# A change to a kernel

A Trainium2 kernel in Tile for eight cores. Each change is traced through the code before it is run; then its result is given, and at the end why.

## The inputs

From the reference program:

~~~python
D_MODEL = 1024
BATCH = 1
SEQ = 1024
DEPTH = 1
D_MIX = D_MODEL
NSA_HEADS = 8
NSA_KV_HEADS = 2
NSA_HEAD_DIM = 64
NSA_WIDTH = NSA_HEADS * NSA_HEAD_DIM
NSA_KV_WIDTH = NSA_KV_HEADS * NSA_HEAD_DIM
CMP_LEN = 32
CMP_STRIDE = 16
CMP_HIDDEN = 2 * NSA_HEAD_DIM
SLC_BLOCK = 64
SLC_TOPN = 16
WINDOW = 512
Q_BLOCK = 128
HG_HEADS = 4
HG_KEY_DIM = 128
HG_VAL_DIM = 128
HG_WIDTH = HG_HEADS * HG_VAL_DIM
HG_CHUNK = 64
ROPE_THETA = 500000.0
ROT_DIM = NSA_HEAD_DIM // 4
D_FF = 4 * D_MODEL
EPS = 1e-6
NEG = -1e30
IN_SPLITS = (NSA_WIDTH, NSA_KV_WIDTH, NSA_KV_WIDTH, NSA_KV_WIDTH, NSA_KV_WIDTH,
             NSA_KV_WIDTH, NSA_KV_WIDTH, NSA_HEADS * 3,
             HG_HEADS * HG_KEY_DIM, HG_HEADS * HG_KEY_DIM, HG_WIDTH, HG_WIDTH)
D_IN = sum(IN_SPLITS)
kernel_name = 'hymba_nsa_hgrn2_block'
_drawn_inputs = setup_float32
def setup_float32(seed: int = 0) -> dict:
    key = jax.random.key(0)
    ks = jax.random.split(key, 18)
    f32 = jnp.float32
    def w(k, shape, fan_in):
        return jax.random.normal(k, shape, f32) * fan_in ** -0.5
    def gain(k, shape):
        return 1.0 + 0.02 * jax.random.normal(k, shape, f32)
    L = DEPTH
    return {
        'x': jax.random.normal(ks[0], (BATCH, SEQ, D_MODEL), f32),
        'attn_norm': gain(ks[1], (L, D_MODEL)),
        'w_in': w(ks[2], (L, D_MODEL, D_IN), D_MODEL),
        'q_norm': gain(ks[3], (L, NSA_HEAD_DIM)),
        'k_norm': gain(ks[4], (L, NSA_HEAD_DIM)),
        'cmp_pe_k': 0.02 * jax.random.normal(ks[5], (L, CMP_LEN, NSA_HEAD_DIM), f32),
        'cmp_w1_k': w(ks[6], (L, CMP_LEN * NSA_HEAD_DIM, CMP_HIDDEN), CMP_LEN * NSA_HEAD_DIM),
        'cmp_w2_k': w(ks[7], (L, CMP_HIDDEN, NSA_HEAD_DIM), CMP_HIDDEN),
        'cmp_pe_v': 0.02 * jax.random.normal(ks[8], (L, CMP_LEN, NSA_HEAD_DIM), f32),
        'cmp_w1_v': w(ks[9], (L, CMP_LEN * NSA_HEAD_DIM, CMP_HIDDEN), CMP_LEN * NSA_HEAD_DIM),
        'cmp_w2_v': w(ks[10], (L, CMP_HIDDEN, NSA_HEAD_DIM), CMP_HIDDEN),
        'nsa_out_norm': gain(ks[11], (L, NSA_WIDTH)),
        'hgrn_lb': 0.5 * jax.random.normal(ks[12], (L + 1, HG_HEADS * HG_KEY_DIM), f32),
        'hgrn_out_norm': gain(ks[13], (L, HG_VAL_DIM)),
        'w_out': w(ks[14], (L, D_MIX, D_MODEL), D_MIX),
        'mlp_norm': gain(ks[15], (L, D_MODEL)),
        'w_mlp_in': w(ks[16], (L, D_MODEL, D_FF), D_MODEL),
        'w_mlp_out': w(ks[17], (L, D_FF, D_MODEL), D_FF),
    }
def setup_float32(seed=0):
    import zlib
    import numpy as np
    out = dict(_drawn_inputs(seed))
    spreads = {}
    factors = {'attn_norm': 3.052,
     'q_norm': 7.249,
     'k_norm': 8.0,
     'cmp_pe_k': 47.903,
     'nsa_out_norm': 36.96,
     'hgrn_out_norm': 7.829,
     'mlp_norm': 11.148,
     'cmp_pe_v': 8.0}
    for name, (base, spread) in spreads.items():
        noise = np.random.default_rng([zlib.crc32(name.encode()), seed]).standard_normal(out[name].shape)
        drawn = base * np.exp(spread * noise) if base else spread * noise
        out[name] = __import__('jax').numpy.asarray(drawn.astype(out[name].dtype))
    for name, factor in factors.items():
        out[name] = (out[name] * factor).astype(out[name].dtype)
    return out
def setup_inputs():
    return {k: jnp.asarray(v).astype(jnp.bfloat16) for k, v in setup_float32(0).items()}
~~~

## The kernel

This version passes the check below. Parts that the changes do not touch are left out, as marked.

~~~python
import numpy as np
import ml_dtypes
import concourse.bass as bass
import concourse.tile as tile
from concourse import mybir
F32 = mybir.dt.float32
F16 = mybir.dt.float16
BF = mybir.dt.bfloat16
U8 = mybir.dt.uint8
ALU = mybir.AluOpType
AF = mybir.ActivationFunctionType
AX = mybir.AxisListType
P = 128
S = 1024
D = 1024
NEG = -1e30
EPS = 1e-6
RG = [list(range(8))]
def input_shard_spec():
    return {}
def _consts():
    i = np.arange(128)
    ident = np.eye(128, dtype=np.float32)
    causal = np.where(i[None, :] > i[:, None], NEG, 0.0)
    causal_t = causal.T.copy()
    far = np.where(i[None, :] <= i[:, None], NEG, 0.0)
    far_t = far.T.copy()
# ... lines 28 to 33 left out
    cb = np.concatenate([ident, causal, causal_t, far, far_t], axis=1).astype(ml_dtypes.bfloat16)
# ... lines 35 to 49 left out
def kernel(tc, ins, outs):
# ... lines 51 to 54 left out
    k.cb_d = nc.inline_tensor(cb_np, name="cb")
# ... lines 56 to 58 left out
    k.pid = pid = nc.partition_id()
    k.wv = ins["w_in"][0].rearrange("(kt p) n -> p kt n", p=P)
    persist = tc.sbuf_pool(name="persist", bufs=1)
    pp = persist.__enter__()
    k.cb = pp.tile([P, 640], BF, name="cbt")
    k.ident = pp.tile([P, P], F16, name="ident16")
    k.y_send = pp.tile([P, 8, 256], F16, name="y_send")
    y_recv = pp.tile([P, 8, 256], F16, name="y_recv")
    k.xown = pp.tile([P, D], BF, name="xown")
    k.wout = pp.tile([P, 8, D], BF, name="wout")
    k.w1 = pp.tile([P, 8, 4096], BF, name="w1")
    k.g_attn = pp.tile([P, 8], BF, name="g_attn")
    k.g_attn32 = pp.tile([P, 8], F32, name="g_attn32")
    k.g_mlp = pp.tile([P, 8], BF, name="g_mlp")
    k.g_no = pp.tile([P, 4], BF, name="g_no")
    k.eps = pp.tile([P, 1], F32, name="epst")
# ... lines 75 to 83 left out
    persist.__exit__(None, None, None)
def _load_rows(k):
    nc, ins = k.nc, k.ins
    nc.sync.dma_start(out=k.xown[:], in_=ins["x"][0, bass.ds(k.pid * P, P), :])
    nc.sync.dma_start(out=k.g_mlp[:], in_=ins["mlp_norm"][0].rearrange("(kt p) -> p kt", p=P))
    nc.sync.dma_start(out=k.g_no[:], in_=ins["nsa_out_norm"][0].rearrange("(kt p) -> p kt", p=P))
    nc.sync.dma_start(out=k.wout[:], in_=ins["w_out"][0].rearrange("(kt p) n -> p kt n", p=P))
    w1v = ins["w_mlp_in"][0].rearrange("(kt p) n -> p kt n", p=P)
    for q in range(3):
        nc.sync.dma_start(out=k.w1[:, :, q * 1024:(q + 1) * 1024], in_=w1v[:, :, q * 1024:(q + 1) * 1024])
def _load_w1_last(k):
    w1v = k.ins["w_mlp_in"][0].rearrange("(kt p) n -> p kt n", p=P)
    k.nc.sync.dma_start(out=k.w1[:, :, 3072:4096], in_=w1v[:, :, 3072:4096])
def _rope(nc, eng, zg, r1, r2, ct, st):
    a, n = zg.shape[1], zg.shape[2]
    eng.tensor_tensor(out=r1, in0=zg[:, :, :, 0:16], in1=ct.unsqueeze(2).to_broadcast([P, a, n, 16]), op=ALU.mult)
    eng.tensor_tensor(out=r2[:, :, :, 0:8], in0=zg[:, :, :, 8:16], in1=st[:, :, 0:8].unsqueeze(2).to_broadcast([P, a, n, 8]), op=ALU.mult)
    eng.tensor_tensor(out=r2[:, :, :, 8:16], in0=zg[:, :, :, 0:8], in1=st[:, :, 8:16].unsqueeze(2).to_broadcast([P, a, n, 8]), op=ALU.mult)
    eng.tensor_tensor(out=zg[:, :, :, 0:16], in0=r1, in1=r2, op=ALU.add)
def _nsa(k):
    tc, nc, ins, wv, ident = k.tc, k.nc, k.ins, k.wv, k.ident
    pid = k.pid % 4
    grp = pid // 2
    nc.scalar.preload_act_table_set("natural_log_exp_and_others")
    with tc.sbuf_pool(name="nsa", bufs=1) as sp, tc.sbuf_pool(name="nsaw", bufs=2) as sw:
        wl = k.w1[:, :, 3072:3072 + 390]
        wg = sp.tile([P, 8, 390], F16, name="wg")
        xT = sp.tile([P, 8, S], BF, name="xT")
        x = ins["x"][0]
        nc.gpsimd.dma_start(out=k.g_attn[:], in_=ins["attn_norm"][0].rearrange("(kt p) -> p kt", p=P))
        nc.gpsimd.dma_start(out=wl[:, :, 384:390], in_=wv[:, :, bass.ds(pid * 6 + 1280, 6)])
        nc.scalar.dma_start(out=wl[:, :, 0:128], in_=wv[:, :, bass.ds(pid * 128, 128)])
        for dst, src in ((128, 2), (192, 4), (256, 3), (320, 5)):
            nc.scalar.dma_start(out=wl[:, :, dst:dst + 64], in_=wv[:, :, bass.ds(grp * 64 + (512 + 128 * src), 64)])
        for kt in range(8):
            nc.sync.dma_start_transpose(out=xT[:, kt, :], in_=x[:, kt * P:(kt + 1) * P])
        cf = sp.tile([P, 256], F32, name="cf_t")
        nc.sync.dma_start(out=k.cb[:], in_=k.cb_d[:])
        nc.sync.dma_start(out=cf[:], in_=k.cf_d[:])
        gqk = sp.tile([P, 2, 64], BF, name="gqk")
        nc.sync.dma_start(out=gqk[:, 0, :], in_=ins["q_norm"][0].partition_broadcast(P))
        nc.sync.dma_start(out=gqk[:, 1, :], in_=ins["k_norm"][0].partition_broadcast(P))
        _load_rows(k)
        identb = k.cb[:, 0:128]
        causal, causal_t, far, far_t = (k.cb[:, 128 * j:128 * (j + 1)] for j in range(1, 5))
        ctab = cf[:, 0:128].rearrange("p (r e) -> p r e", e=16)
        stab = cf[:, 128:256].rearrange("p (r e) -> p r e", e=16)
        ones = sp.tile([P, 512], BF, name="ones1")
        QA = sp.tile([P, 2, 2, S], F16, name="QA")
        TK = sp.tile([P, 2, S], F16, name="TK")
        V3 = sp.tile([P, 8, 2, 65], F16, name="V3")
        gt = sp.tile([P, 8, 4], F32, name="gt")
        nc.vector.memset(k.eps[:], EPS)
        nc.vector.memset(ones[:], 1.0)
        nc.vector.memset(QA[64:128, :, :, :], 0.0)
        nc.vector.memset(TK[64:128, :, :], 1.0)
        nc.gpsimd.memset(V3[:, :, :, 64:65], 1.0)
        nc.gpsimd.memset(k.y_send[:, :, 128:256], 0.0)
        nc.vector.tensor_copy(out=k.g_attn32[:], in_=k.g_attn[:])
        for kt in range(8):
            nc.vector.tensor_scalar(out=wg[:, kt, :], in0=wl[:, kt, :], scalar1=k.g_attn32[:, kt:kt + 1], scalar2=None, op0=ALU.mult)
        _load_w1_last(k)
        nc.vector.tensor_copy(out=ident[:], in_=identb)
        gB = sp.tile([P, 4, 64], F16, name="gB")
        nc.vector.tensor_scalar(out=gB[:, 0:2, :], in0=gqk[:, 0:1, :].to_broadcast([P, 2, 64]), scalar1=0.125, scalar2=None, op0=ALU.mult)
        nc.vector.tensor_copy(out=gB[:, 2:4, :], in_=gqk[:, 1:2, :].to_broadcast([P, 2, 64]))
        r8 = sp.tile([P, 8], F32, name="r8")
        e8 = sp.tile([P, 8], F32, name="e8")
        zg_all = sp.tile([P, 8, 4, 64], F16, name="zg_all")
        with tc.psum_pool(name="ps_n", bufs=1) as ps:
            seq = [0]
            def bank(nm, n, shape, dt=F32):
                seq[0] += 1
                return ps.tile(list(shape), dt, name=f"{nm}_{seq[0]}", offset=2048 * n)
            z = [bank("z", rt, (P, 512)) for rt in range(8)]
            for _ in range(11):
                nc.tensor.matmul(z[7][:], ones[:, 0:128], ones[:], start=True, stop=True, skip_group_check=True)
            xsqs = []
            for g in range(2):
                for kt in range(8):
                    if g == 0:
                        xsq = sw.tile([P, S], BF, name=f"xsq{kt}", bufs=1)
                        nc.scalar.activation(out=xsq[:], in_=xT[:, kt, :], func=AF.Square)
                        xsqs.append(xsq)
                    for rt in range(g * 4, g * 4 + 4):
                        ts = slice(rt * P, (rt + 1) * P)
                        nc.tensor.matmul(z[rt][:, 0:390], xT[:, kt, ts], wg[:, kt, :], start=(kt == 0), stop=(kt == 7), skip_group_check=True)
                    for rt in range(g * 4, g * 4 + 4):
                        ts = slice(rt * P, (rt + 1) * P)
                        nc.tensor.matmul(z[rt][:, 390:391], xsqs[kt][:, ts], ones[:, 0:1], start=False, stop=(kt == 7), skip_group_check=True)
            def norm(rt):
                zz = z[rt]
                nc.scalar.activation(out=r8[:, rt:rt + 1], in_=zz[:, 390:391], func=AF.Ln, scale=1.0 / D, bias=k.eps[:])
                nc.scalar.activation(out=r8[:, rt:rt + 1], in_=r8[:, rt:rt + 1], func=AF.Exp, scale=-0.5)
                nc.vector.tensor_scalar(out=e8[:, rt:rt + 1], in0=zz[:, 390:391], scalar1=EPS / D, scalar2=EPS * EPS, op0=ALU.mult, op1=ALU.add)
                sq = sw.tile([P, 4, 64], F32, tag="sq")
                ss = sw.tile([P, 4], F32, tag="ss")
                rr = sw.tile([P, 4], F32, tag="rr")
                zg = zg_all[:, rt:rt + 1]
                nc.scalar.activation(out=sq[:], in_=zz[:, 0:256].rearrange("p (a b) -> p a b", a=4), func=AF.Square)
                nc.vector.tensor_reduce(out=ss[:], in_=sq[:], axis=AX.X, op=ALU.add)
                nc.scalar.activation(out=rr[:], in_=ss[:], func=AF.Ln, scale=1.0 / 64, bias=e8[:, rt:rt + 1])
                nc.scalar.activation(out=rr[:], in_=rr[:], func=AF.Exp, scale=-0.5)
                nc.vector.tensor_tensor(out=zg[:, 0], in0=zz[:, 0:256].rearrange("p (a b) -> p a b", a=4),
                                        in1=rr[:].unsqueeze(2).to_broadcast([P, 4, 64]), op=ALU.mult)
                nc.scalar.activation(out=V3[:, rt, :, 0:64], in_=zz[:, 256:384].rearrange("p (a b) -> p a b", a=2), func=AF.Copy, scale=r8[:, rt:rt + 1])
                nc.vector.tensor_scalar(out=gt[:, rt, :].rearrange("p (h b) -> p h b", h=2),
                                        in0=zz[:, 384:390].rearrange("p (h b) -> p h b", h=2)[:, :, 1:3],
                                        scalar1=r8[:, rt:rt + 1], scalar2=-80.0, op0=ALU.mult, op1=ALU.max)
                nc.vector.tensor_tensor(out=zg[:, 0], in0=zg[:, 0], in1=gB[:], op=ALU.mult)
            def rope(r0, r1_, eng):
                n = r1_ - r0
                t1 = sw.tile([P, n, 4, 16], F32, tag="r1")
                t2 = sw.tile([P, n, 4, 16], F32, tag="r2")
                _rope(nc, eng, zg_all[:, r0:r1_], t1[:], t2[:], ctab[:, r0:r1_, :], stab[:, r0:r1_, :])
            rot = {"sn": 0, "st": 0}
            def qkv(rt):
                ts = slice(rt * P, (rt + 1) * P)
                pT = bank("pT", rt, (64, 4, P), F16)
                for j in range(4):
                    nc.tensor.transpose(out=pT[:, j, :], in_=zg_all[:, rt, j, :], identity=ident[:])
                nc.vector.tensor_copy(out=QA[0:64, :, :, ts], in_=pT[:, 0:2, :].unsqueeze(1).to_broadcast([64, 2, 2, P]))
                nc.scalar.copy(out=TK[0:64, :, ts], in_=pT[:, 2:4, :])
            def attn(rt, late):
                ts = slice(rt * P, (rt + 1) * P)
                O = bank("O", 3, (P, 4, 65))
                for b in range(2):
                    k0 = 0 if b == 0 else max(0, rt - 4)
                    nb = rt + 1 - k0
                    nch = (nb + 3) // 4
                    nm = sw.tile([P, 3, 2], F32, tag="nm", bufs=4)
                    for ci in range(nch):
                        c0, c1 = ci * 4, min(nb, ci * 4 + 4)
                        last = c1 == nb
                        fm = b == 1 and rt >= 4 and ci == 0
                        Sn = bank("Sn", (0, 4)[rot["sn"] % 2] if late else 0, (P, 2, 512))
                        rot["sn"] += 1
                        for h in range(2):
                            nc.tensor.matmul(Sn[:, h, 0:(c1 - c0) * P], QA[:, b, h, ts], TK[:, b, (k0 + c0) * P:(k0 + c1) * P],
                                             start=True, stop=not (last or fm))
                            if fm:
                                nc.tensor.matmul(Sn[:, h, 0:P], identb, far, start=False, stop=not last)
                            if last:
                                nc.tensor.matmul(Sn[:, h, (c1 - c0 - 1) * P:(c1 - c0) * P], identb, causal, start=False, stop=True)
                        nc.vector.tensor_reduce(out=nm[:, ci, :], in_=Sn[:, :, 0:(c1 - c0) * P], axis=AX.X, op=ALU.max, negate=True)
                    mx = nm[:, 0, :]
                    if nch == 2:
                        nc.vector.tensor_tensor(out=nm[:, 2, :], in0=nm[:, 0, :], in1=nm[:, 1, :], op=ALU.min)
                        mx = nm[:, 2, :]
                    for half, eng in ((0, nc.vector), (1, nc.gpsimd)):
                        hs = slice(half * 64, half * 64 + 64)
                        eng.tensor_tensor(out=QA[64:128, b, :, rt * P + half * 64:rt * P + half * 64 + 64],
                                          in0=ident[hs, hs].unsqueeze(1).to_broadcast([64, 2, 64]),
                                          in1=mx[hs, :].unsqueeze(2).to_broadcast([64, 2, 64]), op=ALU.mult)
                    for h in range(2):
                        PT = sw.tile([P, 8, P], F16, tag="PT", bufs=3)
                        for c0 in range(0, nb, 4):
                            c1 = min(nb, c0 + 4)
                            ST = bank("ST", (2, 6, 7)[rot["st"] % 3] if late else 2, (P, 4, P))
                            rot["st"] += 1
                            for kb in range(c0, c1):
                                mk = causal_t if kb == nb - 1 else (far_t if (b == 1 and rt >= 4 and kb == 0) else None)
                                nc.tensor.matmul(ST[:, kb - c0, :], TK[:, b, (k0 + kb) * P:(k0 + kb + 1) * P], QA[:, b, h, ts],
                                                 start=True, stop=mk is None)
                                if mk is not None:
                                    nc.tensor.matmul(ST[:, kb - c0, :], identb, mk, start=False, stop=True)
                            nc.scalar.activation(out=PT[:, c0:c1, :], in_=ST[:, 0:c1 - c0, :], func=AF.Exp)
                        for kb in range(nb):
                            nc.tensor.matmul(O[:, h * 2 + b, :], PT[:, kb, :], V3[:, k0 + kb, b, :], start=(kb == 0), stop=(kb == nb - 1))
                eg = sw.tile([P, 4], F32, tag="eg")
                co = sw.tile([P, 4], F32, tag="co")
                om = sw.tile([P, 4, 64], F32, tag="om")
                nc.scalar.activation(out=eg[:], in_=gt[:, rt, :], func=AF.Exp, scale=-1.0)
                nc.vector.scalar_tensor_tensor(out=co[:].unsqueeze(2), in0=eg[:].unsqueeze(2), scalar=1.0, in1=O[:, :, 64:65], op0=ALU.add, op1=ALU.mult)
                nc.vector.reciprocal(out=co[:], in_=co[:])
                nc.vector.tensor_tensor(out=om[:], in0=O[:, :, 0:64], in1=co[:].unsqueeze(2).to_broadcast([P, 4, 64]), op=ALU.mult)
                omv = om[:].rearrange("p (h b) d -> p h b d", h=2)
                nc.gpsimd.tensor_tensor(out=k.y_send[:, rt, 0:128].rearrange("p (h d) -> p h d", h=2), in0=omv[:, :, 0, :], in1=omv[:, :, 1, :], op=ALU.add)
            for rt in range(4):
                norm(rt)
                if rt < 2:
                    rope(rt, rt + 1, nc.vector)
                    qkv(rt)
            rope(2, 4, nc.gpsimd)
            qkv(2)
            qkv(3)
            attn(0, False)
            attn(1, False)
            for rt in range(4, 8):
                norm(rt)
            rope(4, 6, nc.gpsimd)
            rope(6, 8, nc.gpsimd)
            for rt in range(4, 8):
                qkv(rt)
            for rt in (3, 4, 5, 6, 7, 2):
                attn(rt, True)
def _hgrn(k):
    tc, nc, ins, wv, ident = k.tc, k.nc, k.ins, k.wv, k.ident
    hd = k.pid % 4
    grp = hd // 2
    nc.scalar.preload_act_table_set("natural_log_exp_and_others")
    with tc.sbuf_pool(name="hg", bufs=1) as sp, tc.sbuf_pool(name="hgw", bufs=2) as sw:
        wls = [k.w1[:, :, 3072 + 256 * j:3072 + 256 * j + 262] for j in range(3)]
        wg = sp.tile([P, 8, 774], F16, name="wgh")
        xT = sp.tile([P, 8, S], BF, name="xTh")
        x = ins["x"][0]
        nc.gpsimd.dma_start(out=k.g_attn[:], in_=ins["attn_norm"][0].rearrange("(kt p) -> p kt", p=P))
        for a in range(2):
            nc.scalar.dma_start(out=wls[0][:, :, a * P:(a + 1) * P], in_=wv[:, :, bass.ds(hd * P + (1304 + 512 * a), P)])
        for kt in range(8):
            nc.sync.dma_start_transpose(out=xT[:, kt, :], in_=x[:, kt * P:(kt + 1) * P])
        for j, off in ((0, 1304 + 1024), (1, 1304 + 1536)):
            nc.sync.dma_start(out=wls[1][:, :, j * P:(j + 1) * P], in_=wv[:, :, bass.ds(hd * P + off, P)])
# ... lines 297 to 300 left out
        lbt = sp.tile([P, 2], BF, name="lbt")
        for j in range(2):
            nc.sync.dma_start(out=lbt[:, j:j + 1], in_=ins["hgrn_lb"][j:j + 1, bass.ds(hd * P, P)].rearrange("a p -> p a"))
        go = sp.tile([P, P], BF, name="go")
        nc.sync.dma_start(out=go[:], in_=ins["hgrn_out_norm"][0].partition_broadcast(P))
        nc.sync.dma_start(out=k.cb[:], in_=k.cb_d[:])
        lm = sp.tile([P, 7, 64], U8, name="lm_t")
        nc.sync.dma_start(out=lm[:].rearrange("p a b -> p (a b)"), in_=k.lm_d[:])
        cf = sp.tile([P, 256], F32, name="cf_h")
        nc.sync.dma_start(out=cf[:], in_=k.cf_d[:])
        gqk = sp.tile([P, 2, 64], BF, name="gqkh")
        nc.sync.dma_start(out=gqk[:, 0, :], in_=ins["q_norm"][0].partition_broadcast(P))
        nc.sync.dma_start(out=gqk[:, 1, :], in_=ins["k_norm"][0].partition_broadcast(P))
        w1c = sp.tile([P, 2, 16, 128], BF, name="w1c")
        nc.sync.dma_start(out=w1c[:, 0], in_=ins["cmp_w1_k"][0].rearrange("(j p) n -> p j n", p=P))
        nc.sync.dma_start(out=w1c[:, 1], in_=ins["cmp_w1_v"][0].rearrange("(j p) n -> p j n", p=P))
        w2c = sp.tile([P, 2, 64], BF, name="w2c")
        nc.sync.dma_start(out=w2c[:, 0, :], in_=ins["cmp_w2_k"][0])
        nc.sync.dma_start(out=w2c[:, 1, :], in_=ins["cmp_w2_v"][0])
        pe = sp.tile([P, 2, 16], BF, name="pe")
        nc.sync.dma_start(out=pe[:, 0, :], in_=ins["cmp_pe_k"][0].rearrange("(j a) d -> (a d) j", a=2))
        nc.sync.dma_start(out=pe[:, 1, :], in_=ins["cmp_pe_v"][0].rearrange("(j a) d -> (a d) j", a=2))
        cm = sp.tile([P, 1536], BF, name="cm_t")
# ... lines 324 to 326 left out
        identb = k.cb[:, 0:128]
        ctab = cf[:, 0:128].rearrange("p (r e) -> p r e", e=16)
        stab = cf[:, 128:256].rearrange("p (r e) -> p r e", e=16)
        mh = sp.tile([P, 64], F32, name="mhalf")
        ones = sp.tile([P, 512], BF, name="onesb")
        avg = sp.tile([P, 1], F32, name="avg")
        QC = sp.tile([P, 2, S], F16, name="QC")
        TC = sp.tile([P, 2, S], F16, name="TC")
        kcA = sp.tile([P, P], F16, name="kcA")
        vcA = sp.tile([P, 65], F16, name="vcA")
# ... lines 337 to 347 left out
        for j, (c0, c1) in enumerate(((0, 256), (256, 512), (512, 774))):
# ... lines 349 to 352 left out
        gB = sp.tile([P, 3, 64], F16, name="gBh")
        nc.vector.tensor_scalar(out=gB[:, 0:2, :], in0=gqk[:, 0:1, :].to_broadcast([P, 2, 64]), scalar1=0.125, scalar2=None, op0=ALU.mult)
        nc.vector.tensor_copy(out=gB[:, 2:3, :], in_=gqk[:, 1:2, :])
        th = sp.tile([P, 6], F32, name="lbth")
        tot = sp.tile([P, 2048], F16, name="tot")
        Q0 = sp.tile([P, S], F16, name="Q0")
        Qb = sp.tile([P, S], F16, name="Qb")
        K0 = sp.tile([P, S], F16, name="K0")
        Kb = sp.tile([P, S], F16, name="Kb")
        VG = sp.tile([P, 8, 2 * P], F16, name="VG")
        V = VG[:, :, 0:P]
        GU = sp.tile([P, 8, P], F16, name="GU")
        G = sp.tile([P, 8, P], F32, name="G")
        SG = sp.tile([P, 8, P], F16, name="SG")
        one = sp.tile([P, 1], F32, name="one")
        nc.vector.memset(one[:], 1.0)
        AT = sp.tile([P, 8, P], F16, name="AT")
        rb = sp.tile([P, S], F32, name="rb")
        r8 = sp.tile([P, 8], F32, name="r8h")
        rh8 = sp.tile([P, 8], F32, name="rh8")
        gt = sp.tile([P, 8, 6], F32, name="gth")
        zc = sp.tile([P, 8, 262], F16, name="zc")
        sqc = sp.tile([P, 8, 3, 64], BF, name="sqc")
        zg_all = sp.tile([P, 8, 3, 64], F16, name="zgh")
        Pc = sp.tile([P, 2, S], F16, name="Pc")
        ST = sp.tile([P, 4, P], F32, name="St")
        S16 = sp.tile([P, 8, P], F16, name="S16")
        KN = sp.tile([P, 8, P], F16, name="KN")
        tc32 = sp.tile([P, 8], F32, name="tc32")
        ssum = sp.tile([P, 8], F32, name="ssum")
        rr8 = sp.tile([P, 8], F32, name="rrh")
        with tc.psum_pool(name="ps_h", bufs=1) as ps:
            seq = [0]
            rot = {"pl": [0, [0, 1]], "f1": [0, [2, 3]], "f2": [0, [6, 7]], "f3": [0, [4, 5]]}
            def at(nm, n, shape=(P, 512), dt=F32):
                seq[0] += 1
                return ps.tile(list(shape), dt, name=f"{nm}_{seq[0]}", offset=2048 * n)
            def bank(tag, shape=(P, 512), dt=F32):
                r = rot[tag]
                r[0] += 1
                return at(tag, r[1][r[0] % 2], shape, dt)
# ... lines 394 to 399 left out
            for kt in range(8):
                xsq = sw.tile([P, S], BF, tag="xsq")
# ... lines 402 to 419 left out
            for n in range(2):
                sl = slice(n * 512, (n + 1) * 512)
                uf = sw.tile([P, 512], F32, tag="u", bufs=3, name="uf")
# ... lines 423 to 426 left out
                uq = sw.tile([P, 512], F32, tag="u", bufs=3, name="uq")
                t2 = sw.tile([P, 512], F32, tag="u", bufs=3, name="t2")
# ... lines 429 to 442 left out
            for t in tanhs:
                tc.add_manual_dep(pre.ins, t.ins.name, order)
            def after_pre(i):
                tc.add_manual_dep(i.ins, pre.ins.name, order)
            def vg(rp):
                pv = bank("f1", (P, 2, 256))
                for a in range(2):
                    rt = rp * 2 + a
                    for kt in range(8):
                        nc.tensor.matmul(pv[:, a, :], xT[:, kt, rt * P:(rt + 1) * P], wg[:, kt, 2 * P:4 * P], start=(kt == 0), stop=(kt == 7))
                for a in range(2):
                    rt = rp * 2 + a
                    nc.scalar.activation(out=VG[:, rt, :], in_=pv[:, a, :], func=AF.Copy, scale=r8[:, rt:rt + 1])
            def cproj(rt):
                zz = bank("f2")
                for kt in range(8):
                    nc.tensor.matmul(zz[:, 0:262], xT[:, kt, rt * P:(rt + 1) * P], wg[:, kt, 512:774], start=(kt == 0), stop=(kt == 7))
                nc.scalar.activation(out=zc[:, rt, :], in_=zz[:, 0:262], func=AF.Copy, scale=r8[:, rt:rt + 1])
                nc.scalar.activation(out=sqc[:, rt], in_=zz[:, 0:192].rearrange("p (a b) -> p a b", a=3), func=AF.Square, scale=r8[:, rt:rt + 1])
            def cnorm(g):
# ... lines 463 to 465 left out
                ss = sw.tile([P, 6], F32, tag="ss")
# ... lines 467 to 472 left out
                r1 = sw.tile([P, 2, 3, 16], F32, tag="r1")
                r2 = sw.tile([P, 2, 3, 16], F32, tag="r2")
# ... lines 475 to 483 left out
            def compress(b):
# ... lines 485 to 490 left out
                bias = sw.tile([P, 2], F32, tag="bias")
                tht = sw.tile([P, 63], F32, tag="tht")
                zz = sw.tile([P, 63], F32, tag="zzc")
                hdn = sw.tile([P, 63], F16, tag="hdn")
# ... lines 495 to 508 left out
            def cattn(h):
# ... lines 510 to 513 left out
                nm = sw.tile([P, 8], F32, tag="nmc")
# ... lines 515 to 527 left out
            def cout():
                eg = sw.tile([P, 8, 2], F32, tag="egc")
                nc.scalar.activation(out=eg[:], in_=gt[:].rearrange("p r (h b) -> p r h b", b=3)[:, :, :, 0], func=AF.Exp, scale=-1.0)
                for q in range(4):
                    O = bank("f2", (P, 2, 2, 65))
# ... lines 533 to 536 left out
                    co = sw.tile([P, 2, 2], F32, tag="coc")
# ... lines 538 to 540 left out
                    nc.vector.tensor_tensor(out=k.y_send[:, q * 2:q * 2 + 2, 128:256].rearrange("p a (h d) -> p a h d", h=2),
                                            in0=O[:, :, :, 0:64], in1=co[:].unsqueeze(3).to_broadcast([P, 2, 2, 64]), op=ALU.mult)
            def level(l, n):
                base = sum(S >> i for i in range(l))
                m = 1 << l
# ... lines 546 to 609 left out
            for n in range(2):
# ... lines 611 to 615 left out
                sq = sw.tile([P, 4, P], F32, tag="u", bufs=3, name="sqo")
# ... lines 617 to 625 left out
def _rows(k, y_recv, out):
    tc, nc, ins, ident = k.tc, k.nc, k.ins, k.ident
    identb = k.cb[:, 0:128]
    with tc.sbuf_pool(name="rows", bufs=1, reuse_waits="tile") as rp, tc.psum_pool(name="ps_r", bufs=2) as ps:
        w2 = rp.tile([P, 32, D], BF, name="w2")
# ... lines 631 to 638 left out
        junk = rp.tile([P, D], F16, name="junk_r")
        ss = rp.tile([P, 4], F32, name="ss_r")
        r = rp.tile([P, 4], F32, name="r_r")
        yn = rp.tile([P, 4, P], F16, name="yn")
        yT = rp.tile([P, 8, P], F16, name="yT")
        t1 = rp.tile([P, D], F32, name="t1")
        x1 = rp.tile([P, D], F32, name="x1")
        x1b = rp.tile([P, D], BF, name="x1b")
        h2T = rp.tile([P, 8, P], BF, name="h2T")
        hid = rp.tile([P, 32, P], BF, name="hid")
        fin = rp.tile([P, 4, 256], BF, name="fin")
        allo = rp.tile([P, 4, 8, 256], BF, name="allo")
        wu = rp.tile([P, 512], BF, name="wu")
        nc.vector.memset(wu[:], 1.0)
        pw = ps.tile([P, 512], F32, tag="po0", name="pw")
        for _ in range(16):
            nc.tensor.matmul(pw[:], wu[:, 0:P], wu[:], start=True, stop=True)
        pth = ps.tile([P, 4, P], F16, tag="pt")
# ... lines 657 to 660 left out
        ptn = ps.tile([P, 4, P], F16, tag="pt")
# ... lines 662 to 668 left out
        for part in (1, 0):
            for n in range(2):
                po = ps.tile([P, 512], F32, tag=f"po{part}", name=f"po{part}{n}")
# ... lines 672 to 678 left out
                else:
                    nc.vector.scalar_tensor_tensor(out=x1b[:, sl], in0=po[:], scalar=r[:, 0:1], in1=t1[:, sl], op0=ALU.mult, op1=ALU.add)
                    nc.vector.scalar_tensor_tensor(out=x1[:, sl], in0=po[:], scalar=r[:, 0:1], in1=t1[:, sl], op0=ALU.mult, op1=ALU.add)
                    pt2 = ps.tile([P, 4, P], BF, tag="pt")
# ... lines 683 to 690 left out
        for hg in range(8):
            ph = ps.tile([P, 4, P], F32, tag=f"po{hg % 2}", name="ph")
# ... lines 693 to 696 left out
            rl = rp.tile([P, 4, P], F32, tag=f"rl{hg % 2}")
# ... lines 698 to 700 left out
        for n in range(4):
            po = ps.tile([P, 256], F32, tag="pm")
# ... lines 703 to 712 left out
~~~

## The check

Each version is built for the chip and then run in the instruction-level simulator with its race detector on. The run must end, and the outputs must be finite and agree with the reference within bounds. A version can fail by a data race, a semaphore race, a deadlock, NaN or inf, wrong values, a read of memory that it has not written, or a refusal by the build. The simulator fills memory that was never written with NaN and refuses most reads of bytes that still belong to an earlier tile. Tile gives a tile its slot at its first write; tiles of one tag take their slots in the order in which the code first writes them, while other ready work may be reordered; a deadlock over slots is found when the kernel is built.

## Change 1, to the kernel above

~~~diff
--- before.py
+++ after.py
@@ -106,17 +106,23 @@
     grp = pid // 2
     nc.scalar.preload_act_table_set("natural_log_exp_and_others")
     with tc.sbuf_pool(name="nsa", bufs=1) as sp, tc.sbuf_pool(name="nsaw", bufs=2) as sw:
-        wl = k.w1[:, :, 3072:3072 + 390]
+        wq = k.w1[:, :, 3072:3200]
+        wkv = k.w1[:, :, 3200:3736]
         wg = sp.tile([P, 8, 390], F16, name="wg")
         xT = sp.tile([P, 8, S], BF, name="xT")
         x = ins["x"][0]
+        def load_x(kt):
+            nc.sync.dma_start_transpose(out=xT[:, kt, :], in_=x[:, kt * P:(kt + 1) * P])
+        def load_kv(h):
+            nc.sync.dma_start(out=wkv[:, h * 4:h * 4 + 4, :], in_=wv[:, h * 4:h * 4 + 4, 768:1304])
         nc.gpsimd.dma_start(out=k.g_attn[:], in_=ins["attn_norm"][0].rearrange("(kt p) -> p kt", p=P))
-        nc.gpsimd.dma_start(out=wl[:, :, 384:390], in_=wv[:, :, bass.ds(pid * 6 + 1280, 6)])
-        nc.scalar.dma_start(out=wl[:, :, 0:128], in_=wv[:, :, bass.ds(pid * 128, 128)])
-        for dst, src in ((128, 2), (192, 4), (256, 3), (320, 5)):
-            nc.scalar.dma_start(out=wl[:, :, dst:dst + 64], in_=wv[:, :, bass.ds(grp * 64 + (512 + 128 * src), 64)])
-        for kt in range(8):
-            nc.sync.dma_start_transpose(out=xT[:, kt, :], in_=x[:, kt * P:(kt + 1) * P])
+        load_kv(0)
+        nc.scalar.dma_start(out=wq, in_=wv[:, :, bass.ds(pid * 128, 128)])
+        load_x(0)
+        load_x(1)
+        load_kv(1)
+        for kt in range(2, 8):
+            load_x(kt)
         cf = sp.tile([P, 256], F32, name="cf_t")
         nc.sync.dma_start(out=k.cb[:], in_=k.cb_d[:])
         nc.sync.dma_start(out=cf[:], in_=k.cf_d[:])
@@ -133,15 +139,22 @@
         TK = sp.tile([P, 2, S], F16, name="TK")
         V3 = sp.tile([P, 8, 2, 65], F16, name="V3")
         gt = sp.tile([P, 8, 4], F32, name="gt")
+        eg = sp.tile([P, 8, 4], F32, name="eg")
+        nc.vector.memset(ones[:], 1.0)
         nc.vector.memset(k.eps[:], EPS)
-        nc.vector.memset(ones[:], 1.0)
-        nc.vector.memset(QA[64:128, :, :, :], 0.0)
-        nc.vector.memset(TK[64:128, :, :], 1.0)
+        nc.vector.tensor_copy(out=k.g_attn32[:], in_=k.g_attn[:])
+        kv5 = wkv[:, :, 0:512].rearrange("p kt (b t g d) -> p kt b t g d", b=2, t=2, g=2)
+        for kt in range(8):
+            gk = k.g_attn32[:, kt:kt + 1]
+            for t in range(2):
+                nc.vector.tensor_scalar(out=wg[:, kt, 128 + 128 * t:256 + 128 * t].rearrange("p (b g d) -> p b g d", b=2, g=1),
+                                        in0=kv5[:, kt, :, t, bass.ds(grp, 1), :], scalar1=gk, scalar2=None, op0=ALU.mult)
+            nc.vector.tensor_scalar(out=wg[:, kt, 384:390], in0=wkv[:, kt, bass.ds(pid * 6 + 512, 6)], scalar1=gk, scalar2=None, op0=ALU.mult)
+            nc.vector.tensor_scalar(out=wg[:, kt, 0:128], in0=wq[:, kt, :], scalar1=gk, scalar2=None, op0=ALU.mult)
+        nc.gpsimd.memset(QA[64:128, :, :, :], 0.0)
+        nc.gpsimd.memset(TK[64:128, :, :], 1.0)
         nc.gpsimd.memset(V3[:, :, :, 64:65], 1.0)
         nc.gpsimd.memset(k.y_send[:, :, 128:256], 0.0)
-        nc.vector.tensor_copy(out=k.g_attn32[:], in_=k.g_attn[:])
-        for kt in range(8):
-            nc.vector.tensor_scalar(out=wg[:, kt, :], in0=wl[:, kt, :], scalar1=k.g_attn32[:, kt:kt + 1], scalar2=None, op0=ALU.mult)
         _load_w1_last(k)
         nc.vector.tensor_copy(out=ident[:], in_=identb)
         gB = sp.tile([P, 4, 64], F16, name="gB")
@@ -156,41 +169,46 @@
                 seq[0] += 1
                 return ps.tile(list(shape), dt, name=f"{nm}_{seq[0]}", offset=2048 * n)
             z = [bank("z", rt, (P, 512)) for rt in range(8)]
-            for _ in range(11):
+            for _ in range(13):
                 nc.tensor.matmul(z[7][:], ones[:, 0:128], ones[:], start=True, stop=True, skip_group_check=True)
             xsqs = []
+            for kt in range(8):
+                xsq = sw.tile([P, S], BF, name=f"xsq{kt}", bufs=1)
+                nc.scalar.activation(out=xsq[:], in_=xT[:, kt, :], func=AF.Square)
+                xsqs.append(xsq)
+            def proj(kt, g):
+                for rt in range(g * 4, g * 4 + 4):
+                    ts = slice(rt * P, (rt + 1) * P)
+                    nc.tensor.matmul(z[rt][:, 0:390], xT[:, kt, ts], wg[:, kt, :], start=(kt == 0), stop=(kt == 7), skip_group_check=True)
+                for rt in range(g * 4, g * 4 + 4):
+                    ts = slice(rt * P, (rt + 1) * P)
+                    nc.tensor.matmul(z[rt][:, 390:391], xsqs[kt][:, ts], ones[:, 0:1], start=False, stop=(kt == 7), skip_group_check=True)
+            for kt in range(4):
+                proj(kt, 0)
+                proj(kt, 1)
             for g in range(2):
-                for kt in range(8):
-                    if g == 0:
-                        xsq = sw.tile([P, S], BF, name=f"xsq{kt}", bufs=1)
-                        nc.scalar.activation(out=xsq[:], in_=xT[:, kt, :], func=AF.Square)
-                        xsqs.append(xsq)
-                    for rt in range(g * 4, g * 4 + 4):
-                        ts = slice(rt * P, (rt + 1) * P)
-                        nc.tensor.matmul(z[rt][:, 0:390], xT[:, kt, ts], wg[:, kt, :], start=(kt == 0), stop=(kt == 7), skip_group_check=True)
-                    for rt in range(g * 4, g * 4 + 4):
-                        ts = slice(rt * P, (rt + 1) * P)
-                        nc.tensor.matmul(z[rt][:, 390:391], xsqs[kt][:, ts], ones[:, 0:1], start=False, stop=(kt == 7), skip_group_check=True)
+                for kt in range(4, 8):
+                    proj(kt, g)
             def norm(rt):
                 zz = z[rt]
-                nc.scalar.activation(out=r8[:, rt:rt + 1], in_=zz[:, 390:391], func=AF.Ln, scale=1.0 / D, bias=k.eps[:])
-                nc.scalar.activation(out=r8[:, rt:rt + 1], in_=r8[:, rt:rt + 1], func=AF.Exp, scale=-0.5)
-                nc.vector.tensor_scalar(out=e8[:, rt:rt + 1], in0=zz[:, 390:391], scalar1=EPS / D, scalar2=EPS * EPS, op0=ALU.mult, op1=ALU.add)
                 sq = sw.tile([P, 4, 64], F32, tag="sq")
                 ss = sw.tile([P, 4], F32, tag="ss")
                 rr = sw.tile([P, 4], F32, tag="rr")
                 zg = zg_all[:, rt:rt + 1]
                 nc.scalar.activation(out=sq[:], in_=zz[:, 0:256].rearrange("p (a b) -> p a b", a=4), func=AF.Square)
+                nc.vector.tensor_scalar(out=e8[:, rt:rt + 1], in0=zz[:, 390:391], scalar1=EPS / D, scalar2=EPS * EPS, op0=ALU.mult, op1=ALU.add)
                 nc.vector.tensor_reduce(out=ss[:], in_=sq[:], axis=AX.X, op=ALU.add)
                 nc.scalar.activation(out=rr[:], in_=ss[:], func=AF.Ln, scale=1.0 / 64, bias=e8[:, rt:rt + 1])
                 nc.scalar.activation(out=rr[:], in_=rr[:], func=AF.Exp, scale=-0.5)
                 nc.vector.tensor_tensor(out=zg[:, 0], in0=zz[:, 0:256].rearrange("p (a b) -> p a b", a=4),
                                         in1=rr[:].unsqueeze(2).to_broadcast([P, 4, 64]), op=ALU.mult)
+                (nc.vector if rt < 4 else nc.gpsimd).tensor_tensor(out=zg[:, 0], in0=zg[:, 0], in1=gB[:], op=ALU.mult)
+                nc.scalar.activation(out=r8[:, rt:rt + 1], in_=zz[:, 390:391], func=AF.Ln, scale=1.0 / D, bias=k.eps[:])
+                nc.scalar.activation(out=r8[:, rt:rt + 1], in_=r8[:, rt:rt + 1], func=AF.Exp, scale=-0.5)
                 nc.scalar.activation(out=V3[:, rt, :, 0:64], in_=zz[:, 256:384].rearrange("p (a b) -> p a b", a=2), func=AF.Copy, scale=r8[:, rt:rt + 1])
                 nc.vector.tensor_scalar(out=gt[:, rt, :].rearrange("p (h b) -> p h b", h=2),
                                         in0=zz[:, 384:390].rearrange("p (h b) -> p h b", h=2)[:, :, 1:3],
                                         scalar1=r8[:, rt:rt + 1], scalar2=-80.0, op0=ALU.mult, op1=ALU.max)
-                nc.vector.tensor_tensor(out=zg[:, 0], in0=zg[:, 0], in1=gB[:], op=ALU.mult)
             def rope(r0, r1_, eng):
                 n = r1_ - r0
                 t1 = sw.tile([P, n, 4, 16], F32, tag="r1")
@@ -202,81 +220,148 @@
                 pT = bank("pT", rt, (64, 4, P), F16)
                 for j in range(4):
                     nc.tensor.transpose(out=pT[:, j, :], in_=zg_all[:, rt, j, :], identity=ident[:])
-                nc.vector.tensor_copy(out=QA[0:64, :, :, ts], in_=pT[:, 0:2, :].unsqueeze(1).to_broadcast([64, 2, 2, P]))
                 nc.scalar.copy(out=TK[0:64, :, ts], in_=pT[:, 2:4, :])
-            def attn(rt, late):
+                if rt < 2:
+                    nc.vector.tensor_copy(out=QA[0:64, :, :, ts], in_=pT[:, 0:2, :].unsqueeze(1).to_broadcast([64, 2, 2, P]))
+                else:
+                    nc.vector.tensor_copy(out=QA[0:64, 0, :, ts], in_=pT[:, 0:2, :])
+                    nc.gpsimd.tensor_copy(out=QA[0:64, 1, :, ts], in_=QA[0:64, 0, :, ts])
+            Os = {}
+            def unit(rt, lanes, late, final):
                 ts = slice(rt * P, (rt + 1) * P)
-                O = bank("O", 3, (P, 4, 65))
-                for b in range(2):
-                    k0 = 0 if b == 0 else max(0, rt - 4)
-                    nb = rt + 1 - k0
-                    nch = (nb + 3) // 4
-                    nm = sw.tile([P, 3, 2], F32, tag="nm", bufs=4)
-                    for ci in range(nch):
-                        c0, c1 = ci * 4, min(nb, ci * 4 + 4)
-                        last = c1 == nb
-                        fm = b == 1 and rt >= 4 and ci == 0
-                        Sn = bank("Sn", (0, 4)[rot["sn"] % 2] if late else 0, (P, 2, 512))
-                        rot["sn"] += 1
-                        for h in range(2):
-                            nc.tensor.matmul(Sn[:, h, 0:(c1 - c0) * P], QA[:, b, h, ts], TK[:, b, (k0 + c0) * P:(k0 + c1) * P],
-                                             start=True, stop=not (last or fm))
-                            if fm:
-                                nc.tensor.matmul(Sn[:, h, 0:P], identb, far, start=False, stop=not last)
-                            if last:
-                                nc.tensor.matmul(Sn[:, h, (c1 - c0 - 1) * P:(c1 - c0) * P], identb, causal, start=False, stop=True)
-                        nc.vector.tensor_reduce(out=nm[:, ci, :], in_=Sn[:, :, 0:(c1 - c0) * P], axis=AX.X, op=ALU.max, negate=True)
-                    mx = nm[:, 0, :]
+                L = len(lanes)
+                b0 = lanes[0][0]
+                one_b = all(b == b0 for b, h in lanes)
+                k0 = max(0, rt - 4) if (one_b and b0 == 1) else 0
+                nb = rt + 1 - k0
+                far_on = one_b and b0 == 1 and rt >= 4
+                per = 4 if one_b else nb
+                nch = (nb + per - 1) // per
+                nm = sw.tile([P, 3, 4], F32, tag="nm", bufs=4)
+                A = []
+                def chunk(ci):
+                    c0, c1 = ci * per, min(nb, ci * per + per)
+                    last = c1 == nb
+                    fm = far_on and ci == 0
+                    Sn = bank("Sn", (0, 4)[rot["sn"] % 2] if late else 0, (P, L, 1024 // L))
+                    rot["sn"] += 1
+                    for j, (b, h) in enumerate(lanes):
+                        nc.tensor.matmul(Sn[:, j, 0:(c1 - c0) * P], QA[:, b, h, ts], TK[:, b, (k0 + c0) * P:(k0 + c1) * P],
+                                         start=True, stop=not (last or fm), skip_group_check=True)
+                        if fm:
+                            nc.tensor.matmul(Sn[:, j, 0:P], identb, far, start=False, stop=not last, skip_group_check=True)
+                        if last:
+                            nc.tensor.matmul(Sn[:, j, (c1 - c0 - 1) * P:(c1 - c0) * P], identb, causal, start=False, stop=True, skip_group_check=True)
+                    nc.vector.tensor_reduce(out=nm[:, ci, 0:L], in_=Sn[:, :, 0:(c1 - c0) * P], axis=AX.X, op=ALU.max, negate=True)
+                for ci in range(nch):
+                    A.append(lambda ci=ci: chunk(ci))
+                def diag():
+                    mx = nm[:, 0, 0:L]
                     if nch == 2:
-                        nc.vector.tensor_tensor(out=nm[:, 2, :], in0=nm[:, 0, :], in1=nm[:, 1, :], op=ALU.min)
-                        mx = nm[:, 2, :]
+                        nc.vector.tensor_tensor(out=nm[:, 2, 0:L], in0=nm[:, 0, 0:L], in1=nm[:, 1, 0:L], op=ALU.min)
+                        mx = nm[:, 2, 0:L]
                     for half, eng in ((0, nc.vector), (1, nc.gpsimd)):
                         hs = slice(half * 64, half * 64 + 64)
-                        eng.tensor_tensor(out=QA[64:128, b, :, rt * P + half * 64:rt * P + half * 64 + 64],
-                                          in0=ident[hs, hs].unsqueeze(1).to_broadcast([64, 2, 64]),
-                                          in1=mx[hs, :].unsqueeze(2).to_broadcast([64, 2, 64]), op=ALU.mult)
-                    for h in range(2):
-                        PT = sw.tile([P, 8, P], F16, tag="PT", bufs=3)
-                        for c0 in range(0, nb, 4):
-                            c1 = min(nb, c0 + 4)
-                            ST = bank("ST", (2, 6, 7)[rot["st"] % 3] if late else 2, (P, 4, P))
-                            rot["st"] += 1
-                            for kb in range(c0, c1):
-                                mk = causal_t if kb == nb - 1 else (far_t if (b == 1 and rt >= 4 and kb == 0) else None)
-                                nc.tensor.matmul(ST[:, kb - c0, :], TK[:, b, (k0 + kb) * P:(k0 + kb + 1) * P], QA[:, b, h, ts],
-                                                 start=True, stop=mk is None)
-                                if mk is not None:
-                                    nc.tensor.matmul(ST[:, kb - c0, :], identb, mk, start=False, stop=True)
-                            nc.scalar.activation(out=PT[:, c0:c1, :], in_=ST[:, 0:c1 - c0, :], func=AF.Exp)
-                        for kb in range(nb):
-                            nc.tensor.matmul(O[:, h * 2 + b, :], PT[:, kb, :], V3[:, k0 + kb, b, :], start=(kb == 0), stop=(kb == nb - 1))
-                eg = sw.tile([P, 4], F32, tag="eg")
+                        qs = slice(rt * P + half * 64, rt * P + half * 64 + 64)
+                        if one_b:
+                            dst = QA[64:128, b0, :, qs]
+                        else:
+                            dst = QA[64:128, :, :, qs].rearrange("p b h q -> p (b h) q")
+                        eng.tensor_tensor(out=dst, in0=ident[hs, hs].unsqueeze(1).to_broadcast([64, L, 64]),
+                                          in1=mx[hs, :].unsqueeze(2).to_broadcast([64, L, 64]), op=ALU.mult)
+                blocks = [(j, nb - 1) for j in range(L)]
+                if far_on:
+                    blocks += [(j, 0) for j in range(L)]
+                nmask = len(blocks)
+                mid = [kb for kb in range(nb - 1) if not (far_on and kb == 0)]
+                blocks += [(j, kb) for j in range(L) for kb in mid]
+                PT = sw.tile([P, 16, P], F16, tag="PT", bufs=3)
+                where = {blk: i for i, blk in enumerate(blocks)}
+                B = []
+                def st(c0):
+                    c1 = min(len(blocks), c0 + 4)
+                    T = bank("ST", (2, 6, 7)[rot["st"] % 3] if late else 2, (P, 4, P))
+                    rot["st"] += 1
+                    for i in range(c0, c1):
+                        j, kb = blocks[i]
+                        b, h = lanes[j]
+                        nc.tensor.matmul(T[:, i - c0, :], TK[:, b, (k0 + kb) * P:(k0 + kb + 1) * P], QA[:, b, h, ts], start=True, stop=i >= nmask)
+                        if i < nmask:
+                            nc.tensor.matmul(T[:, i - c0, :], identb, causal_t if i < L else far_t, start=False, stop=True)
+                    nc.scalar.activation(out=PT[:, c0:c1, :], in_=T[:, 0:c1 - c0, :], func=AF.Exp)
+                def pv(j):
+                    if rt not in Os:
+                        Os[rt] = bank("O", 3, (P, 4, 65))
+                    b, h = lanes[j]
+                    ks = sorted(range(nb), key=lambda kb: -where[j, kb])
+                    for n, kb in enumerate(ks):
+                        nc.tensor.matmul(Os[rt][:, h * 2 + b, :], PT[:, where[j, kb], :], V3[:, k0 + kb, b, :],
+                                         start=(n == 0), stop=(n == nb - 1), skip_group_check=True)
+                for c0 in range(0, len(blocks), 4):
+                    B.append(lambda c0=c0: st(c0))
+                C = [lambda j=j: pv(j) for j in range(L)]
+                if final:
+                    C.append(lambda: combine(rt))
+                return A, diag, B, C
+            def combine(rt):
+                O = Os[rt]
                 co = sw.tile([P, 4], F32, tag="co")
                 om = sw.tile([P, 4, 64], F32, tag="om")
-                nc.scalar.activation(out=eg[:], in_=gt[:, rt, :], func=AF.Exp, scale=-1.0)
-                nc.vector.scalar_tensor_tensor(out=co[:].unsqueeze(2), in0=eg[:].unsqueeze(2), scalar=1.0, in1=O[:, :, 64:65], op0=ALU.add, op1=ALU.mult)
+                nc.vector.scalar_tensor_tensor(out=co[:].unsqueeze(2), in0=eg[:, rt, :].unsqueeze(2), scalar=1.0, in1=O[:, :, 64:65], op0=ALU.add, op1=ALU.mult)
                 nc.vector.reciprocal(out=co[:], in_=co[:])
                 nc.vector.tensor_tensor(out=om[:], in0=O[:, :, 0:64], in1=co[:].unsqueeze(2).to_broadcast([P, 4, 64]), op=ALU.mult)
                 omv = om[:].rearrange("p (h b) d -> p h b d", h=2)
                 nc.gpsimd.tensor_tensor(out=k.y_send[:, rt, 0:128].rearrange("p (h d) -> p h d", h=2), in0=omv[:, :, 0, :], in1=omv[:, :, 1, :], op=ALU.add)
+            def pipeline(units, ahead):
+                for i in range(ahead):
+                    if i < len(units):
+                        for f in units[i][0]:
+                            f()
+                        units[i][1]()
+                carry = []
+                for i, (A, dg, B, C) in enumerate(units):
+                    nxt = []
+                    if i + ahead < len(units):
+                        nxt = list(units[i + ahead][0]) + [units[i + ahead][1]]
+                    mine = B + carry
+                    carry = C
+                    n = max(len(mine), len(nxt))
+                    for s in range(n):
+                        if s < len(nxt):
+                            nxt[s]()
+                        if s < len(B):
+                            B[s]()
+                        if s + len(B) < len(mine):
+                            mine[s + len(B)]()
+                    for f in mine[len(B) + n:]:
+                        f()
+                for f in carry:
+                    f()
+            both = [(0, 0), (0, 1), (1, 0), (1, 1)]
             for rt in range(4):
                 norm(rt)
                 if rt < 2:
                     rope(rt, rt + 1, nc.vector)
                     qkv(rt)
+                if rt == 1:
+                    nc.scalar.activation(out=eg[:, 0:2], in_=gt[:, 0:2], func=AF.Exp, scale=-1.0)
             rope(2, 4, nc.gpsimd)
             qkv(2)
             qkv(3)
-            attn(0, False)
-            attn(1, False)
+            nc.scalar.activation(out=eg[:, 2:4], in_=gt[:, 2:4], func=AF.Exp, scale=-1.0)
+            pipeline([unit(0, both, False, True), unit(1, both, False, True)], 1)
             for rt in range(4, 8):
                 norm(rt)
-            rope(4, 6, nc.gpsimd)
-            rope(6, 8, nc.gpsimd)
+                if rt % 2:
+                    rope(rt - 1, rt + 1, nc.gpsimd)
+            nc.scalar.activation(out=eg[:, 4:8], in_=gt[:, 4:8], func=AF.Exp, scale=-1.0)
             for rt in range(4, 8):
                 qkv(rt)
+            us = []
             for rt in (3, 4, 5, 6, 7, 2):
-                attn(rt, True)
+                us.append(unit(rt, both[0:2], True, False))
+                us.append(unit(rt, both[2:4], True, True))
+            pipeline(us, 2)
 def _hgrn(k):
     tc, nc, ins, wv, ident = k.tc, k.nc, k.ins, k.wv, k.ident
     hd = k.pid % 4
~~~

### Trace

1. The diff, hunk by hunk.
   - Loads: `wl` (390 columns of `k.w1`) becomes `wq` (w1 columns 3072:3200) and `wkv` (3200:3736). Two `load_kv` DMAs on sync are interleaved with the `load_x` transposes.
   - Prologue: new `eg` [P,8,4]; `wg` built by four scaled copies per kt, two forms with a register slice on VectorE; the memsets of QA and TK go to GpSimd.
   - Projection: 13 warm-up matmuls; `proj(kt, g)` runs kt 0..3 for both halves, then 4..7 per half, on z banks 0..7.
   - `norm`: order changed; the gB product goes to GpSimd for rt >= 4.
   - `qkv`: TK copy first; for rt >= 2 the second QA copy goes on GpSimd.
   - `attn` becomes `unit`/`combine`/`pipeline`: tags nm ([P,3,4], 4 slots), PT ([P,16,P], 3 slots), banks Sn 0-1 and 4-5, ST 2/6/7, O 3.

2. Weight columns. IN_SPLITS puts src j at 512+128j, so 768:1304 holds src 2, 3, 4, 5 (512 columns) and 24 gates: 536, and 3200+536 = 3736. `(b t g d)` gives b0t0 = src2, b0t1 = src3, b1t0 = src4, b1t1 = src5. For t=0, `wg[128:256]` receives src2, src4; for t=1, `wg[256:384]` receives src3, src5. The removed list was (128,2), (192,4), (256,3), (320,5): equal. Gates: 1280-768 = 512, hence `pid * 6 + 512`; pid=3 ends at 536. All 390 columns of wg are written. Both sides of the copy have shape [P,2,1,64].

3. Does the register slice on VectorE lose an ordering? `load_kv(h)` writes all 536 columns of kt 4h..4h+3, so whichever columns the slice is taken to cover, the read overlaps that one writer. `_load_w1_last` writes 3072:4096 for every kt, so it overlaps the reader in the same way and is traced later. `_load_rows` covers only 0:3072; if the tracker were wider than needed, the copies would merely wait for DMAs issued earlier on sync, none of which waits for VectorE. The offset is even bf16 columns, on element size. A register-held start is something the Trainium skill (SBUF) speaks of as existing for engine operands. How the builder forms it is unseen; pid values already feed sync, scalar and gpsimd slices.

4. Memsets. QA[64:128] and TK[64:128] are still written in full before `chunk` reads QA[:, b, h, ts]. GpSimd reaches SBUF, and the cross-engine wait is Tile's.

5. PSUM bits in the projection. z[7] takes 13 start=True writes, then kt=0 with start=True clears its bank. Per the Trainium skill (PSUM), start clears bits over the whole bank: column 390 at kt=0 comes with start=False after the 0:390 write, finds its bit clear and overwrites. At kt=1 both parts accumulate. Each rt has its own bank, so interleaving eight groups never clears another group. kt runs 0..3, then 4..7, once for each rt, with stop at 7. xsqs[kt] is written before the matmul that reads it.

6. `norm`: e8 is written before `Ln` reads it as bias; r8 is final before V3 and gt. The gB product now precedes these, touching only zg and gB, both SBUF, legal on GpSimd. `rope(rt-1, rt+1)` at rt=5 and 7 follows the products for 4,5 and 6,7. eg[:,0:2] comes after norm(1), 2:4 after norm(3), 4:8 after norm(7): every slice is written before `combine`. gt's floor of -80 keeps exp near 5.5e34, finite.

7. `qkv`: QA b=0 from PSUM on VectorE, then `nc.gpsimd.tensor_copy(out=QA[0:64, 1...], in_=QA[0:64, 0...])`: SBUF to SBUF, shape [64,2,128] both sides. No PSUM operand reaches GpSimd.

8. Early units, L=4. rt=0: nb=1, per=1, Sn is (P,4,256) = 4096 bytes, banks 0 and 1; lane 1 ends at byte 2048, so no output crosses a bank. Lane 0's score and causal matmuls both finish before lane 1's start=True; clearing bits keeps data. rt=1 fills 256 columns. nm[:,0,0:4] is written by the reduce. In `diag`, the (b h) merge of QA gives index 2b+h, which matches `both`. The VectorE half has its SBUF inputs at partitions 0:64 in one quadrant.

9. Late units. rt=7, b=0: k0=0, nb=8, nch=2; both nm rows are written, then row 2 by min. rt=7, b=1: k0=3, nb=5, far_on. Chunk 0 covers kb 0..3 with the far mask on kb 0, chunk 1 kb 4 with causal on its only block. rt=3, b=1: no far mask, nb=4. Each QA[64:128, b] region is zero until that unit's `diag`, since the two units of one rt use different b.

10. Blocks. rt=7, b=0: two causal blocks, then 14 mid ones: 16, exactly PT's extent. rt=7, b=1: (0,4),(1,4),(0,0),(1,0), nmask=4, then 6 mid: 10. `i < L` selects causal_t, otherwise far_t, applied to kb=4 and kb=0: right. Each block's mask matmul follows its own start, before the next start in that bank. `pv` walks all nb blocks; `where` maps (j,kb) to the PT index, and V3[:, k0+kb, b] matches.

11. O. `pv(j)` emits a complete group, so later starts in bank 3 clear only bits of finished groups. Both units of rt write indices h*2+b: 0,2 then 1,3. All four exist at `combine`.

12. `pipeline` by hand, ahead=2. Units 0 and 1 run A and diag. i=0: unit 2's A+diag beside B0. i=1: unit 3's A+diag, B1, and C0. Middle i=5: unit 7, B5, C4. i=11: no next, B11, C10, then C11 at the tail. At each s the calls are nxt[s], B[s], carry[s]; n >= len(B)+len(carry), so nothing is skipped or repeated. Diag of a unit always precedes its B.

13. Slots: could allocation close a cycle? All twelve nm and PT tiles are named up front, but slots come at first write. PT: B(i) writes while C(i-1) reads, so 2 live against 3. nm dies at its diag, so one or two live against 4. O for rt=4 first writes in C2, after C1 ended with combine(3). Sn and ST tiles are written and read inside one call. The traced order satisfies every slot wait, leaving no cycle.

14. Bank handover. Early Sn, ST and O use banks 0..3, whose z and pT reads precede; z[4..7] are untouched until norm(4..7), then pT 4..7, then late use. Released tiles carry the waits.

15. Space: PT grows 6 KiB in all, eg by 128 bytes. Named buffers here come to roughly 170 KiB against about 208: far off.

16. Left-out lines are not touched by the diff; nothing is guessed from them.

17. Weighing: no fault was met. The riskiest new access is the VectorE read of `kv5[:, kt, :, t, bass.ds(grp, 1), :]`, closed by `load_kv` writing the whole 536 columns and `_load_w1_last` overwriting the whole range later. The riskiest ordering is bank 3, closed by `combine(rt)` standing last in C. The forecast is a pass, with a residue of doubt about the register operand.

Verdict before the run: it passes the check (chance of passing: 80 in 100).

### Result

The version passed the check.

## Why change 1 passed

A near version produced NaN or inf:

~~~text
concourse.bass_interp.WorkerFailure: Worker process crashed during simulation: 1 (exit code 1), 2 (exit code 1), 3 (exit code 1), 4 (exit code 1)
Worker 1 raised bass_rust.NonfiniteError: dt.float32@ST_15_504_set:[[512, 128], [1, 512]]_acted has 84 nonfinite elements, 0.128173828125%
(The other workers' errors are in this exception's `raised`, and on stderr.)
~~~

From that version to this one:

~~~diff
--- before.py
+++ after.py
@@ -132,5 +132,5 @@
         _load_rows(k)
         identb = k.cb[:, 0:128]
-        causal, far = k.cb[:, 128:256], k.cb[:, 384:512]
+        causal, causal_t, far, far_t = (k.cb[:, 128 * j:128 * (j + 1)] for j in range(1, 5))
         ctab = cf[:, 0:128].rearrange("p (r e) -> p r e", e=16)
         stab = cf[:, 128:256].rearrange("p (r e) -> p r e", e=16)
@@ -273,4 +273,5 @@
                 if far_on:
                     blocks += [(j, 0) for j in range(L)]
+                nmask = len(blocks)
                 mid = [kb for kb in range(nb - 1) if not (far_on and kb == 0)]
                 blocks += [(j, kb) for j in range(L) for kb in mid]
@@ -285,12 +286,8 @@
                         j, kb = blocks[i]
                         b, h = lanes[j]
-                        nc.tensor.matmul(T[:, i - c0, :], TK[:, b, (k0 + kb) * P:(k0 + kb + 1) * P], QA[:, b, h, ts], start=True, stop=True)
+                        nc.tensor.matmul(T[:, i - c0, :], TK[:, b, (k0 + kb) * P:(k0 + kb + 1) * P], QA[:, b, h, ts], start=True, stop=i >= nmask)
+                        if i < nmask:
+                            nc.tensor.matmul(T[:, i - c0, :], identb, causal_t if i < L else far_t, start=False, stop=True)
                     nc.scalar.activation(out=PT[:, c0:c1, :], in_=T[:, 0:c1 - c0, :], func=AF.Exp)
-                    if c0 == 0:
-                        nc.gpsimd.affine_select(out=PT[:, 0:L, :], in_=PT[:, 0:L, :], pattern=[[0, L], [1, P]], compare_op=ALU.is_ge,
-                                                fill=0.0, base=0, channel_multiplier=-1)
-                        if far_on:
-                            nc.gpsimd.affine_select(out=PT[:, L:2 * L, :], in_=PT[:, L:2 * L, :], pattern=[[0, L], [-1, P]], compare_op=ALU.is_gt,
-                                                    fill=0.0, base=0, channel_multiplier=1)
                 def pv(j):
                     if rt not in Os:
~~~

The riskiest place is the exponent. `chunk` adds `causal` (and `far`) to `Sn` before `tensor_reduce(... negate=True)`, so the maximum that `diag` puts into `QA[64:128]` covers allowed keys only. A forbidden key's score may lie far above it. The code decides the case: the mask must be in `T` before `func=AF.Exp` reads it. `nc.tensor.matmul(T[:, i - c0, :], identb, causal_t if i < L else far_t, start=False, stop=True)` does that; the -1e30 makes those exponentials zero.

The near version left `T` unmasked, took the exponential, and only then zeroed the forbidden entries with `affine_select` on `PT`. Its message names `ST_15` and 84 nonfinite of 65536 elements (128 × 512). Counting `bank` calls (8 z, 4 pT, Sn_13, Sn_14) makes `ST_15` the tile of `unit(0, ...)`, whose four blocks are all diagonal. They are infinities: this version adds only the mask to the same scores and passes, and a NaN or +inf score would have stayed nonfinite through the mask. Gains near 7.249 and 8 with 0.125 over 64 dimensions allow scores near 464, against about 11.1 where fp16 overflows and 88.7 for fp32. The simulator stopped before the selects could matter; their effect on a chip is not run. The kernel before change 1 was protected by `mk`, added to `ST` before its exponential.

The trace in hindsight. The forecast was right. Step 10 decided it: each masked block gets its mask matmul after its own start, with `causal_t` and `far_t` on the right blocks. It never asked whether a forbidden score could overflow the exponential, the risk that the near version ran into. Step 8 is false where it says "partitions 0:64 in one quadrant": 64 partitions span two quadrants of 32; both inputs start in quadrant 0. The result settles the doubt of step 3 for the build and the simulator: the register-held slices on VectorE are accepted and give right values. Step 3 had left open how the builder forms that slice. Step 15 is slightly off: the change also removes the old two-slot `eg` of 16 bytes each, so `eg` grows by less than 128 bytes, and it leaves out `nm`, which grows from 24 to 48 bytes a slot; neither matters against the limit.

To carry over. When a change moves or regroups masking around a softmax whose maximum is taken over masked scores, check that every masked block receives its mask before the exponential reads it, because zeroing afterwards does not stop overflow in between.
